# One transformer block with banded attention, gated linear attention and squared-ReLU MLP

A Trainium2 kernel in Tile, and a series of changes to it. Each change is traced through the code, then its result is given.

The kernel keeps 512 tokens on chip as [128, 512] tiles of one shared tag `u` in the ar pool and streams every weight unit in `UNITS` through wst. ScalarE and VectorE split each unit into a rounded part `hi` and a remainder `lo`, and `three` forms a product from three TensorE matmuls accumulated in a PSUM bank. Attention scores, softmax, the gated linear attention and all norms but the last are Python generators in `side`, which use the four sm banks. `run` calls `step()` after each piece of at most eight projection matmuls, and `step()` alternates between the first two generators, so this work is issued between pieces of the projections. Tile derives all waits from tile accesses and passes a slot on only when every accessor of its tile is done.

## The inputs

The reference program's inputs, by name, type and shape:

~~~text
x: float32 [1, 512, 1024]
p: float32 [1, 1, 512, 256]
ln1: float32 [1, 1024]
w_in: float32 [1, 1024, 9744]
w_a2: float32 [1, 16, 512]
b_a: float32 [1, 512]
gla_gn: float32 [1, 1024]
w_o_gla: float32 [1, 1024, 1024]
w_o_attn: float32 [1, 512, 1024]
w_out: float32 [1, 1024, 1024]
ln2: float32 [1, 1024]
w_mlp1: float32 [1, 1024, 4096]
w_mlp2: float32 [1, 4096, 1024]
ln3: float32 [1, 1024]
w_pp: float32 [1, 256, 1024]
w_pg: float32 [1, 1024, 1024]
rel_bias: float32 [32, 12]
ln_f: float32 [1024]
~~~

## The kernel

This version passes the check below.

~~~python
import math
from contextlib import ExitStack
import numpy as np
import concourse.bass as bass
import concourse.tile as tile
from concourse import mybir
from concourse._compat import with_exitstack
F32 = mybir.dt.float32
F32R = mybir.dt.float32r
I32 = mybir.dt.int32
AF = mybir.ActivationFunctionType
OP = mybir.AluOpType
AX = mybir.AxisListType
PSUM = bass.MemoryType.PSUM
DRAM = bass.MemoryType.DRAM
P = 128
T = 512
D = 1024
KC = D // P
EPS = 1e-6
NEG = -1e30
HD_SCALE = 128 ** -0.5
NS = 3
GQ, GK, GV, GR, GHA, ATT, GATE = 0, 512, 1024, 2048, 3072, 3088, 7696
def att_col(g, which):
    return ATT + (g * 3 + which) * 512
def weight_units():
    u = []
    def fm(name, src, col, n, row=0):
        for j in range(n):
            u.append((f"{name}.{j}", "fm", src, row, col + j * P))
    def tm(name, src, col):
        for i in range(4):
            u.append((f"{name}.{i}", "tm", src, i * 2 * P, col))
    fm("q1", "w_in", att_col(1, 0), 4)
    u = u[NS:]
    fm("k1", "w_in", att_col(1, 1), 4)
    fm("q2", "w_in", att_col(2, 0), 4)
    fm("k2", "w_in", att_col(2, 1), 4)
    tm("v1", "w_in", att_col(1, 2))
    tm("v2", "w_in", att_col(2, 2))
    fm("q0", "w_in", att_col(0, 0), 4)
    fm("k0", "w_in", att_col(0, 1), 4)
    tm("v0", "w_in", att_col(0, 2))
    fm("gq", "w_in", GQ, 4)
    fm("gk", "w_in", GK, 4)
    tm("gv0", "w_in", GV)
    tm("gv1", "w_in", GV + 512)
    fm("r", "w_in", GR, 8)
    for j in range(KC):
        u.append((f"gb.{j}", "fm", "w_in", 0, GATE + D + j * P))
        if j % 2 == 0:
            u.append((f"oa.{j // 2}", "half", "w_o_attn", 0, j * P))
    for j in range(KC):
        u.append((f"ga.{j}", "fm", "w_in", 0, GATE + j * P))
        u.append((f"og.{j}", "fm", "w_o_gla", 0, j * P))
    fm("wo", "w_out", 0, 8)
    fm("m10", "w_mlp1", 0, 8)
    for g in range(1, 5):
        if g < 4:
            fm(f"m1{g}", "w_mlp1", g * D, 8)
        fm(f"m2{g - 1}", "w_mlp2", 0, 8, row=(g - 1) * D)
    for j in range(2):
        u.append((f"pp{j}.0", "tm", "w_pp", 0, j * 512))
    for j in range(2):
        tm(f"pg{j}", "w_pg", j * 512)
    return u
UNITS = weight_units()
UNIT = {u[0]: i for i, u in enumerate(UNITS)}
C_LN1, C_LN2, C_LN3, C_BA, C_GN, C_N = 0, 8, 16, 24, 28, 36
W0, W12 = 384, 256
NU, NW, AHEAD, PIECE, WAYS = 72, 5, 3, 8, 2
@with_exitstack
def block_kernel(ctx, tc, xT, ws, pT, wts, wha, wa2, vec, lnf, rel, onehot, ident_d, mask_d, out):
    nc = tc.nc
    V, S, TE, SY, GP = nc.vector, nc.scalar, nc.tensor, nc.sync, nc.gpsimd
    const = ctx.enter_context(tc.tile_pool(name="const", bufs=1))
    wst = ctx.enter_context(tc.tile_pool(name="wst", bufs=2))
    wsp = ctx.enter_context(tc.tile_pool(name="wsp", bufs=NW))
    st = ctx.enter_context(tc.tile_pool(name="st", bufs=2))
    ar = ctx.enter_context(tc.tile_pool(name="ar", bufs=NU))
    mm = ctx.enter_context(tc.tile_pool(name="mm", bufs=4, space=PSUM))
    sm = ctx.enter_context(tc.tile_pool(name="sm", bufs=4, space=PSUM))
    dr = ctx.enter_context(tc.tile_pool(name="dr", bufs=1, space=DRAM))
    ctx.enter_context(tc.manual_schedule())
    def u32(name="u"):
        return ar.tile([P, T], F32, tag="u", name=name)
    def u32r(name="ur"):
        return ar.tile([P, T], F32R, tag="u", name=name)
    def mmt():
        return mm.tile([P, T], F32, tag="mm", name="mmt")
    def smt():
        return sm.tile([P, T], F32, tag="sm", name="smt")
    side = []
    def step():
        if side:
            g = side.pop(0)
            if next(g, "end") != "end":
                side.insert(min(WAYS - 1, len(side)), g)
    def drain():
        while side:
            step()
    ready = {}
    order = [0]
    def fetch(upto):
        while order[0] <= min(upto, len(UNITS) - 1):
            i = order[0]
            w = wst.tile([P, 1024], F32, tag="w", name="w")
            SY.dma_start(w, wts[i])
            hi = wsp.tile([P, 1024], F32R, tag="hi", name="hi")
            S.activation(hi, w, AF.Copy)
            lo = wsp.tile([P, 1024], F32R, tag="lo", name="lo")
            V.tensor_tensor(lo, w, hi.bitcast(F32), op=OP.subtract)
            ready[UNITS[i][0]] = (hi, lo)
            order[0] += 1
    def weight(name, ahead=AHEAD):
        fetch(UNIT[name] + ahead)
        return ready[name]
    def run(mms, n=PIECE):
        for i in range(0, len(mms), n):
            for o, l, r, a, b in mms[i:i + n]:
                TE.matmul(o, lhsT=l, rhs=r, start=a, stop=b)
            step()
    def three(ps, pairs):
        res, n = [], len(pairs)
        for i, ((lh, ll), (rh, rl)) in enumerate(pairs):
            res += [(ps, lh, rh, i == 0, False), (ps, lh, rl, False, False), (ps, ll, rh, False, i == n - 1)]
        return res
    def cols(t, c):
        return t[0][:, c], t[1][:, c]
    def fm(name, rhs, off=0, w=None):
        w = w or weight(name)
        ps = mmt()
        run(three(ps, [(cols(w, slice(off + i * P, off + (i + 1) * P)), rhs[i]) for i in range(len(rhs))]))
        return ps
    def tmaj(name, lhs, evac, cls=False):
        n = len(lhs) // 2
        for i in range(n):
            weight(f"{name}.{i}", 0)
        for tt in range(4):
            tok = slice(tt, T, 4) if cls else slice(tt * P, (tt + 1) * P)
            ps = mmt()
            mms = three(ps, [(cols(lhs[k], tok), cols(ready[f"{name}.{k // 2}"], slice((k % 2) * 512, (k % 2 + 1) * 512)))
                             for k in range(len(lhs))])
            if tt < 3:
                run(mms)
                fetch(UNIT[f"{name}.{n - 1}"] + max(0, tt + NW - n - 2))
            else:
                for i in range(n):
                    run(mms[6 * i:6 * i + 6])
                    fetch(UNIT[f"{name}.{n - 1}"] + NW - n + i)
            evac(tt, ps)
    def split(x, out=None):
        hi, lo = out or (u32r(), u32r())
        S.activation(hi, x, AF.Copy)
        V.tensor_tensor(lo, x, hi.bitcast(F32), op=OP.subtract)
        return hi, lo
    def split_scaled(x, col):
        hi, lo = u32r(), u32r()
        S.activation(hi, x, AF.Copy, scale=cv[:, col:col + 1])
        V.scalar_tensor_tensor(out=lo, in0=x, scalar=cv[:, col:col + 1], in1=hi.bitcast(F32),
                               op0=OP.mult, op1=OP.subtract)
        return hi, lo
    def rsqrt_mean(r, ss, n, inv):
        v = st.tile([P, n], F32, tag=f"rv{n}", name="rv")
        V.tensor_scalar(v, ss, inv, EPS, op0=OP.mult, op1=OP.add)
        GP.tensor_tensor(r, v, mh[:, 0:n], op=OP.pow)
    def sq_add(acc, x, first):
        if first:
            S.activation(acc, x, AF.Square)
        else:
            t = u32()
            S.activation(t, x, AF.Square)
            V.tensor_tensor(acc, acc, t, op=OP.add)
    def rms_tok(acc):
        ps = smt()
        for i in range(4):
            TE.matmul(ps[:, i:i + 1], lhsT=acc[:, i * P:(i + 1) * P], rhs=ones[:, 0:1], start=True, stop=True)
        r = const.tile([P, 4], F32, name="rtok", bufs=3)
        rsqrt_mean(r, ps[:, 0:4], 4, 1.0 / D)
        return r
    def rms_gen(acc, res):
        r = rms_tok(acc)
        dg = u32()
        V.tensor_tensor(dg.rearrange("p (a b) -> p a b", a=4), ident[:, None, :].to_broadcast([P, 4, P]),
                        r[:, :, None].to_broadcast([P, 4, P]), op=OP.mult)
        yield
        pb = smt()
        TE.matmul(pb, lhsT=ones, rhs=dg, start=True, stop=True)
        bc = const.tile([P, T], F32, tag="rstd", name="rstd", bufs=2)
        S.activation(bc, pb, AF.Copy)
        res += [r, bc, pb]
    cv = const.tile([P, C_N], F32, name="cv")
    SY.dma_start(cv, vec)
    xr, wr = [], []
    for k in range(KC):
        t = u32()
        SY.dma_start(t, xT[k * P:(k + 1) * P, :])
        xr.append(t)
        t = u32()
        SY.dma_start(t[:, 0:NS * P], ws[k])
        wr.append(t)
    ident = const.tile([P, P], F32, name="ident")
    SY.dma_start(ident, ident_d)
    whs = const.tile([P, KC, 32], F32, name="whs")
    SY.dma_start(whs, wha)
    ones = const.tile([P, P], F32, name="ones")
    GP.memset(ones, 1.0)
    mh = const.tile([P, 4], F32, name="mh")
    GP.memset(mh, -0.5)
    rst = u32()
    GP.memset(rst, 1.0)
    GP.memset(rst[:, ::64], 0.0)
    xsr = []
    acc = u32()
    q1ps = [mmt() for _ in range(NS)]
    for k in range(KC):
        xh, xl = split_scaled(xr[k], C_LN1 + k)
        xsr.append((xh, xl))
        hi, lo = u32r(), u32r()
        c = slice(0, NS * P)
        S.activation(hi[:, c], wr[k][:, c], AF.Copy)
        V.tensor_tensor(lo[:, c], wr[k][:, c], hi[:, c].bitcast(F32), op=OP.subtract)
        sq_add(acc, xr[k], k == 0)
        for i in range(NS):
            c = slice(i * P, (i + 1) * P)
            TE.matmul(q1ps[i], lhsT=hi[:, c], rhs=xh, start=k == 0, stop=False)
            TE.matmul(q1ps[i], lhsT=hi[:, c], rhs=xl, start=False, stop=False)
            TE.matmul(q1ps[i], lhsT=lo[:, c], rhs=xh, start=False, stop=k == KC - 1)
    fetch(0)
    norm1, low, zin = [], [], []
    rbs = const.tile([P, T], F32, name="rbs")
    rcls = const.tile([P, 4], F32, name="rcls")
    mask = const.tile([P, P], I32, name="mask")
    WB = W0 + 2 * W12
    bias0, bias12 = [], []
    def setup():
        yield from rms_gen(acc, norm1)
        S.activation(rbs, norm1[2], AF.Copy, scale=HD_SCALE)
        V.tensor_tensor(whs, whs, cv[:, C_LN1:C_LN1 + KC, None].to_broadcast([P, KC, 32]), op=OP.mult)
        r_dram = dr.tile([T], F32, name="r_dram")
        GP.dma_start(r_dram.rearrange("(b t) -> t b", t=P), norm1[0])
        GP.dma_start(rcls, r_dram.rearrange("(m c) -> m c", c=4))
        GP.dma_start(mask, mask_d)
        wa = u32()
        GP.dma_start(wa, wa2)
        ra = u32()
        V.memset(ra[0:33, 0:12], NEG)
        GP.dma_start(ra[0:32, 0:12], rel)
        ohs = []
        for o, w in ((0, W0), (W0, 2 * W12)):
            oh = u32()
            GP.dma_start(oh[0:33, 0:w], onehot[:, o:o + w])
            ohs.append(oh)
        yield
        pha = smt()
        for k in range(KC):
            j = 32 * (k % 4)
            TE.matmul(pha[j:j + 32, :], lhsT=whs[:, k, :], rhs=xr[k], start=k < 4, stop=k >= 4)
        ha = u32()
        V.tensor_tensor(ha, pha, norm1[1], op=OP.mult)
        yield
        zin.extend([split(wa), split(ha)])
        yield
        c_dram = dr.tile([4, WB], F32, name="c_dram")
        for g, (o, w) in enumerate(((0, W0), (W0, W12), (W0 + W12, W12))):
            pc = smt()
            oh = ohs[0] if g == 0 else ohs[1][:, (g - 1) * W12:g * W12]
            TE.matmul(pc[0:4, 0:w], lhsT=ra[0:33, 4 * g:4 * g + 4], rhs=oh[0:33, 0:w], start=True, stop=True)
            cs = u32()
            V.tensor_copy(cs[0:4, 0:w], pc[0:4, 0:w])
            GP.dma_start(c_dram[:, o:o + w], cs[0:4, 0:w])
            yield
        cb_dram = dr.tile([4, P, WB], F32, name="cb_dram")
        for h in range(4):
            GP.dma_start(cb_dram[h], c_dram[h:h + 1, :].to_broadcast([P, WB]))
        yield
        for h in range(4):
            base = cb_dram[h]
            def band(o, w):
                return bass.AP(tensor=base.tensor, offset=base.offset + o + 127, ap=[[WB - 1, P], [1, w]])
            bt = u32()
            bias0.append(bt[:, 0:256])
            bias12.append(bt[:, 256:512])
            GP.dma_start(bt[:, 0:256], band(0, 256))
            for g in (0, 1):
                GP.dma_start(bt[:, 256 + g * P:256 + (g + 1) * P], band(W0 + g * W12, P))
        yield
    def cm(ap):
        return ap.rearrange("p (m c) -> p c m", c=4)
    def c3(ap):
        return ap.rearrange("p (c m) -> p c m", c=4)
    def qk_evac(ps, rb, cls):
        o = u32()
        if cls:
            V.tensor_tensor(c3(o), cm(ps), cm(rb), op=OP.mult)
        else:
            V.tensor_tensor(o, ps, rb, op=OP.mult)
        return o
    def qk(name, rb, cls=False, j0=0):
        return [qk_evac(fm(f"{name}.{j}", xsr), rb, cls) for j in range(j0, 4)]
    def vproj(name, cls=False, parts=False):
        res = []
        def evac(tt, ps):
            sc = (rcls if cls else norm1[0])[:, tt:tt + 1]
            o = u32r() if parts else u32()
            S.activation(o, ps, AF.Copy, scale=sc)
            if parts:
                lo = u32r()
                V.scalar_tensor_tensor(out=lo, in0=ps, scalar=sc, in1=o.bitcast(F32), op0=OP.mult, op1=OP.subtract)
                o = (o, lo)
            res.append(o)
        tmaj(name, xsr, evac, cls)
        return res
    def softmax(ps, n0, bias, nm, sums, col, prob):
        p3 = ps.rearrange("p (a k) -> p a k", a=2)
        q3 = prob.rearrange("p (a k) -> p a k", a=2)
        if n0:
            for a, s in ((0, n0), (1, 0)):
                V.tensor_tensor(q3[:, a, s:], p3[:, a, s:], bias[:, s:], op=OP.add)
                V.tensor_reduce(nm[:, col + a:col + a + 1], q3[:, a, s:], axis=AX.X, op=OP.max, negate=True)
        else:
            V.tensor_tensor(q3, p3, bias[:, None, :].to_broadcast([P, 2, 256]), op=OP.add)
            V.tensor_reduce(nm[:, col:col + 2], q3, axis=AX.X, op=OP.max, negate=True)
        for a, s in ((0, n0), (1, 0)):
            S.activation(q3[:, a, s:], q3[:, a, s:], AF.Exp, bias=nm[:, col + a:col + a + 1],
                         accum_out=sums[:, col + a:col + a + 1])
    st12 = const.tile([P, 2, 16], F32, name="st12")
    st0 = const.tile([P, 2, 16], F32, name="st0")
    sn = const.tile([P, 2, 16], F32, name="sn")
    p12, p0 = [], []
    def scores12():
        for h in range(4):
            for cp in range(2):
                ps = smt()
                for a in range(2):
                    c = slice((2 * cp + a) * P, (2 * cp + a + 1) * P)
                    TE.matmul(ps[:, a * 256:a * 256 + P], lhsT=q1[h][:, c], rhs=k1[h][:, c], start=True, stop=True)
                    TE.matmul(ps[:, a * 256 + P:a * 256 + 256], lhsT=q2[h][:, c], rhs=k2[h][:, c],
                              start=True, stop=True)
                yield
                pr = u32()
                softmax(ps, 0, bias12[h], st12[:, 0, :], st12[:, 1, :], h * 4 + cp * 2, pr)
                p12.append(pr)
                yield
        s_dram = dr.tile([8, T], F32, name="s_dram")
        GP.dma_start(s_dram.rearrange("r (m c) -> m r c", c=4), st12.rearrange("p s (h c) -> p (s h) c", c=4))
        s_row = u32()
        GP.dma_start(s_row[0:32, 0:P], s_dram.rearrange("r (b t) -> (r b) t", b=4))
        for _ in range(6):
            yield
        pst = smt()
        TE.transpose(pst[:, 0:32], s_row[0:32, 0:P], ident[0:32, 0:32])
        yield
        V.tensor_copy(sn.rearrange("p a b -> p (a b)"), pst[:, 0:32])
    def scores0():
        for h in range(4):
            for bp in range(2):
                ps = smt()
                for a in range(2):
                    b = 2 * bp + a
                    lo = 0 if b else P
                    TE.matmul(ps[:, a * 256 + lo:a * 256 + 256], lhsT=q0[h][:, b * P:(b + 1) * P],
                              rhs=k0[h][:, (b - 1) * P + lo:(b + 1) * P], start=True, stop=True)
                yield
                pr = u32()
                softmax(ps, P if bp == 0 else 0, bias0[h], st0[:, 0, :], st0[:, 1, :], h * 4 + bp * 2, pr)
                p0.append(pr)
                yield
    cn0 = const.tile([P, 16], F32, name="cn0")
    cc = const.tile([P, 4, 4], F32, name="cc")
    def weights():
        def small(name):
            return st.tile([P, 16], F32, tag=name, name=name, bufs=1)
        nmx, e0, e1, e2, dn, cn1 = (small(n) for n in ("nmx", "e0", "e1", "e2", "dn", "cn1"))
        V.tensor_tensor(nmx, st0[:, 0, :], sn[:, 0, :], op=OP.min)
        V.tensor_tensor(e0, nmx, st0[:, 0, :], op=OP.subtract)
        V.tensor_tensor(e1, nmx, sn[:, 0, :], op=OP.subtract)
        S.activation(e0, e0, AF.Exp)
        S.activation(e1, e1, AF.Exp)
        yield
        V.tensor_tensor(e2, e0, st0[:, 1, :], op=OP.mult)
        V.tensor_tensor(dn, e1, sn[:, 1, :], op=OP.mult)
        V.tensor_tensor(dn, dn, e2, op=OP.add)
        V.reciprocal(dn, dn)
        V.tensor_tensor(cn0, e0, dn, op=OP.mult)
        V.tensor_tensor(cn1, e1, dn, op=OP.mult)
        yield
        pct = smt()
        TE.transpose(pct[0:16, 0:P], cn1, ident)
        ct = u32()
        V.tensor_copy(ct[0:16, 0:P], pct[0:16, 0:P])
        k_dram = dr.tile([4, T], F32, name="k_dram")
        GP.dma_start(k_dram.rearrange("h (b t) -> (h b) t", b=4), ct[0:16, 0:P])
        GP.dma_start(cc, k_dram.rearrange("h (m c) -> m h c", c=4))
        yield
    oa = [None] * 4
    def pv(h):
        hs = slice(h * P, (h + 1) * P)
        def scaled(pr, col, lo):
            for a in range(2):
                V.tensor_scalar(pr[:, a * 256 + lo[a]:a * 256 + 256], pr[:, a * 256 + lo[a]:a * 256 + 256],
                                col[a], None, op0=OP.mult)
        def ptrans(pr, lo):
            pt = smt()
            for i in range(lo[0] // P, 4):
                TE.transpose(pt[:, i * P:(i + 1) * P], pr[:, i * P:(i + 1) * P], ident)
            sb = u32()
            S.activation(sb[:, lo[0]:], pt[:, lo[0]:], AF.Copy)
            return sb
        los = [[P, 0], [0, 0], [0, 0], [0, 0]]
        prs = [p0[2 * h], p0[2 * h + 1], p12[2 * h], p12[2 * h + 1]]
        for i in range(2):
            scaled(prs[i], [cn0[:, h * 4 + i * 2 + a:h * 4 + i * 2 + a + 1] for a in range(2)], los[i])
        yield
        for i in range(2):
            scaled(prs[2 + i], [cc[:, h, i * 2 + a:i * 2 + a + 1] for a in range(2)], los[2 + i])
        sbs = []
        for i in range(4):
            sbs.append(ptrans(prs[i], los[i]))
            yield
        pu = smt()
        for b in range(4):
            sb, a = sbs[b // 2], b % 2
            o = pu[:, b * P:(b + 1) * P]
            TE.matmul(o, lhsT=v0[b][:, hs], rhs=sb[:, a * 256 + P:a * 256 + 256], start=True, stop=b == 0)
            if b:
                TE.matmul(o, lhsT=v0[b - 1][:, hs], rhs=sb[:, a * 256:a * 256 + P], start=False, stop=True)
        yield
        u0 = u32()
        S.activation(u0, pu, AF.Copy)
        pu = smt()
        for c in range(4):
            sb, a = sbs[2 + c // 2], c % 2
            o = pu[:, c * P:(c + 1) * P]
            TE.matmul(o, lhsT=v1[c][:, hs], rhs=sb[:, a * 256:a * 256 + P], start=True, stop=False)
            TE.matmul(o, lhsT=v2[c][:, hs], rhs=sb[:, a * 256 + P:a * 256 + 256], start=False, stop=True)
        yield
        V.tensor_tensor(cm(u0), c3(pu), cm(u0), op=OP.add)
        oa[h] = split(u0)
        yield
    gb_ = []
    def decay():
        for h in range(4):
            pz = smt()
            c = slice(h * P, (h + 1) * P)
            for o, l, r, a, b in three(pz, [(cols(zin[0], c), zin[1])]):
                TE.matmul(o, lhsT=l, rhs=r, start=a, stop=b)
            yield
            ba = cv[:, C_BA + h:C_BA + h + 1]
            t, la, b = u32(), u32(), u32()
            S.activation(t, pz, AF.Abs, bias=ba)
            V.tensor_scalar(la, pz, ba, 0.0, op0=OP.add, op1=OP.min)
            S.activation(t, t, AF.Exp, scale=-1.0)
            S.activation(t, t, AF.Ln, bias=1.0)
            yield
            V.tensor_tensor(la, la, t, op=OP.subtract)
            V.tensor_tensor_scan(b, rst, la, 0.0, op0=OP.mult, op1=OP.add)
            gb_.append(b)
            yield
    def v8(ap):
        return ap.rearrange("p (n c) -> p n c", c=64)
    gp_ = [None] * 4
    def gprep(h):
        b, q, k = gb_[h], gq[h], gk[h]
        b8 = v8(b)
        e, ex, ea = u32(), u32(), u32()
        ex8, ea8 = v8(ex), v8(ea)
        S.activation(e, b, AF.Exp, scale=1.0 / 16.0)
        V.tensor_tensor(ex8[:, 0::2, :], b8[:, 0::2, 63:64].to_broadcast([P, 4, 64]), b8[:, 0::2, :],
                        op=OP.subtract)
        V.tensor_tensor(ea8[:, 1::2, :], b8[:, 1::2, 63:64].to_broadcast([P, 4, 64]), b8[:, 1::2, :],
                        op=OP.subtract)
        yield
        S.activation(ex8[:, 0::2, :], ex8[:, 0::2, :], AF.Exp, scale=1.0 / 16.0)
        S.activation(ea8[:, 1::2, :], ea8[:, 1::2, :], AF.Exp, scale=1.0 / 16.0)
        dec = st.tile([P, 8], F32, tag=f"dec{h}", name="dec", bufs=1)
        V.tensor_copy(dec, e[:, 63::64])
        V.tensor_tensor(q, q, e, op=OP.mult)
        yield
        S.activation(ex8[:, 1::2, :], b8[:, 1::2, :], AF.Exp, scale=-1.0 / 16.0)
        S.activation(ea8[:, 0::2, :], b8[:, 0::2, :], AF.Exp, scale=-1.0 / 16.0)
        q8 = v8(q)
        qp = u32()
        qp8 = v8(qp)
        V.tensor_copy(qp8[:, 0::2, :], q8[:, 0::2, :])
        V.tensor_tensor(qp8[:, 1::2, :], q8[:, 1::2, :], dec[:, 0::2, None].to_broadcast([P, 4, 64]), op=OP.mult)
        yield
        kx, kp = u32(), u32()
        V.tensor_tensor(kx, k, ex, op=OP.mult)
        V.tensor_tensor(k, k, ea, op=OP.mult)
        yield
        kp8 = v8(kp)
        V.tensor_tensor(kp8[:, 0::2, :], v8(kx)[:, 0::2, :], dec[:, 1::2, None].to_broadcast([P, 4, 64]), op=OP.mult)
        V.tensor_copy(kp8[:, 1::2, :], v8(k)[:, 1::2, :])
        dab = st.tile([P, 4], F32, tag=f"dab{h}", name="dab", bufs=1)
        V.tensor_tensor(dab, dec[:, 0::2], dec[:, 1::2], op=OP.mult)
        gp_[h] = (q, k, kx, kp, qp, dab)
    og = [None] * KC
    def mm3(o, l, lc, r, start, stop):
        for i, (a, b) in enumerate(((0, 0), (0, 1), (1, 0))):
            TE.matmul(o, lhsT=l[a][:, lc], rhs=r[b], start=start and i == 0, stop=stop and i == 2)
    def gla(h):
        yield from gprep(h)
        q, k, kx, kp, qp, dab = gp_[h]
        at = u32()
        GP.memset(at, 0.0)
        vh = [cols(gv[h // 2][p], slice((h % 2) * 256, (h % 2 + 1) * 256)) for p in range(4)]
        pk = smt()
        for p in range(3):
            TE.transpose(pk[:, p * P:(p + 1) * P], kp[:, p * P:(p + 1) * P], ident)
        yield
        kt = (u32r(), u32r())
        kc = slice(0, 3 * P)
        S.activation(kt[0][:, kc], pk[:, kc], AF.Copy)
        V.tensor_tensor(kt[1][:, kc], pk[:, kc], kt[0][:, kc].bitcast(F32), op=OP.subtract)
        pa = smt()
        for p in range(4):
            TE.matmul(pa[:, p * P + 64:(p + 1) * P], lhsT=kx[:, p * P:(p + 1) * P],
                      rhs=q[:, p * P + 64:(p + 1) * P], start=True, stop=True)
            TE.matmul(pa[0:64, p * P:p * P + 64], lhsT=k[:, p * P:p * P + 64],
                      rhs=q[:, p * P:p * P + 64], start=True, stop=True)
        yield
        at3, pa3 = (t.rearrange("p (a b) -> p a b", a=4) for t in (at, pa))
        V.copy_predicated(at3[0:64, :, 0:64], mask[0:64, None, 0:64].to_broadcast([64, 4, 64]), pa3[0:64, :, 0:64])
        S.activation(at3[0:64, :, 64:P], pa3[0:64, :, 64:P], AF.Copy)
        V.copy_predicated(at3[64:P, :, 64:P], mask[64:P, None, 64:P].to_broadcast([64, 4, 64]), pa3[64:P, :, 64:P])
        atr = split(at)
        s, ss = None, [None]
        for ps_ in ((0, 1), (2,)):
            pu = smt()
            for p in ps_:
                mm3(pu[:, (p % 2) * 256:(p % 2 + 1) * 256], kt, slice(p * P, (p + 1) * P), vh[p], True, True)
            if 0 in ps_:
                qps = split(qp)
            yield
            for p in ps_:
                up = pu[:, (p % 2) * 256:(p % 2 + 1) * 256]
                sb = u32()
                if p == 0:
                    V.tensor_copy(sb[:, 0:256], up)
                else:
                    V.scalar_tensor_tensor(out=sb[:, 0:256], in0=s[:, 0:256], scalar=dab[:, p:p + 1], in1=up,
                                           op0=OP.mult, op1=OP.add)
                s = sb
                sr = u32r()
                S.activation(sr[:, 0:256], s[:, 0:256], AF.Copy)
                V.tensor_tensor(sr[:, 256:512], s[:, 0:256], sr[:, 0:256].bitcast(F32), op=OP.subtract)
                ss.append((sr[:, 0:256], sr[:, 256:512]))
        ons = []
        for half in range(2):
            po = smt()
            for a in range(2):
                p = 2 * half + a
                c = slice(p * P, (p + 1) * P)
                o = po[:, a * 256:(a + 1) * 256]
                mm3(o, atr, c, vh[p], True, p == 0)
                if p:
                    mm3(o, qps, c, ss[p], False, True)
            yield
            sq = st.tile([P, 2], F32, tag="gsq", name="gsq", bufs=4)
            r = st.tile([P, 2], F32, tag="grs", name="grs", bufs=4)
            on = u32()
            for a in range(2):
                S.activation(on[:, a * 256:(a + 1) * 256], po[:, a * 256:(a + 1) * 256], AF.Square,
                             accum_out=sq[:, a:a + 1])
            rsqrt_mean(r, sq, 2, 1.0 / 256.0)
            yield
            for a in range(2):
                S.activation(on[:, a * 256:(a + 1) * 256], po[:, a * 256:(a + 1) * 256], AF.Copy,
                             scale=r[:, a:a + 1])
            ons.append(on)
        yield
        for f in range(2):
            pts = smt()
            for p in range(4):
                TE.transpose(pts[:, p * P:(p + 1) * P],
                             ons[p // 2][:, (p % 2) * 256 + f * P:(p % 2) * 256 + (f + 1) * P], ident)
            yield
            j = 2 * h + f
            V.scalar_tensor_tensor(out=rg[j], in0=pts, scalar=cv[:, C_GN + j:C_GN + j + 1], in1=rg[j],
                                   op0=OP.mult, op1=OP.mult)
            og[j] = split(rg[j])
    side.append(setup())
    q1t = fm("q1.3", xsr)
    rbc = norm1[1]
    q1 = [qk_evac(p, rbs, True) for p in q1ps + [q1t]]
    k1 = qk("k1", rbc, True)
    q2 = qk("q2", rbs, True)
    k2 = qk("k2", rbc, True)
    drain()
    side.append(scores12())
    v1 = vproj("v1", True)
    v2 = vproj("v2", True)
    q0 = qk("q0", rbs)
    side.append(decay())
    k0 = qk("k0", rbc)
    drain()
    side.append(scores0())
    v0 = vproj("v0")
    gq = qk("gq", rbs)
    drain()
    side.append(weights())
    gk = qk("gk", rbc)
    drain()
    side.extend(pv(h) for h in range(4))
    gv = [vproj("gv0", parts=True)]
    gv.append(vproj("gv1", parts=True))
    side.extend(gla(h) for h in range(4))
    def gate(name, j):
        pg = fm(f"{name}.{j}", xsr)
        g = u32()
        V.tensor_tensor(g, pg, rbc, op=OP.mult)
        return g
    rg = []
    for j in range(KC):
        g = gate("r", j)
        s = u32()
        S.activation(s, g, AF.Sigmoid)
        V.tensor_tensor(g, g, s, op=OP.mult)
        rg.append(g)
    tb = []
    for j in range(KC):
        g = gate("gb", j)
        S.activation(g, g, AF.Sigmoid)
        py = fm(None, oa, (j % 2) * 512, weight(f"oa.{j // 2}"))
        V.tensor_tensor(g, py, g, op=OP.mult)
        tb.append(g)
    drain()
    mix = []
    for j in range(KC):
        g = gate("ga", j)
        S.activation(g, g, AF.Sigmoid)
        py = fm(f"og.{j}", og)
        V.tensor_tensor(g, py, g, op=OP.mult)
        V.tensor_tensor(tb[j], tb[j], g, op=OP.add)
        mix.append(split(tb[j]))
    xx = []
    for j in range(KC):
        t = u32()
        GP.dma_start(t, xT[j * P:(j + 1) * P, :])
        xx.append(t)
    x1s, acc1, norm2 = [], u32(), []
    for j in range(KC):
        ps = fm(f"wo.{j}", mix)
        V.tensor_tensor(xx[j], xx[j], ps, op=OP.add)
        x1s.append(split_scaled(xx[j], C_LN2 + j))
        sq_add(acc1, xx[j], j == 0)
    side.append(rms_gen(acc1, norm2))
    acts, x2s, acc2 = {}, [], u32()
    def mlp1(g):
        acts[g] = []
        for j in range(8):
            ps = fm(f"m1{g}.{j}", x1s)
            if g == 0 and j == 0:
                drain()
            hh = u32()
            V.scalar_tensor_tensor(out=hh, in0=ps, scalar=0.0, in1=norm2[1], op0=OP.max, op1=OP.mult)
            S.activation(hh, hh, AF.Square)
            acts[g].append(split(hh))
    def mlp2(g, last=False):
        for j in range(8):
            ps = fm(f"m2{g}.{j}", acts[g])
            V.tensor_tensor(xx[j], xx[j], ps, op=OP.add)
            if last:
                x2s.append(split_scaled(xx[j], C_LN3 + j))
                sq_add(acc2, xx[j], j == 0)
        del acts[g]
    mlp1(0)
    for g in range(1, 4):
        mlp1(g)
        mlp2(g - 1)
    pt = []
    for k in range(2):
        t = u32()
        GP.dma_start(t, pT[k * P:(k + 1) * P, :])
        pt.append(split(t))
    lnb = [u32(), u32()]
    for g in range(2):
        GP.dma_start(lnb[g], lnf[:, g * 512:(g + 1) * 512].to_broadcast([P, 512]))
    mlp2(3, True)
    pps = []
    def evac_pp(tt, ps):
        t = u32()
        S.activation(t, ps, AF.Copy)
        pps.append(t)
    x2t, rt3 = [], []
    def to_tokens():
        yield
        rt3.append(rms_tok(acc2))
        yield
        for g in range(2):
            for tt in range(4):
                ps = smt()
                for i in range(4):
                    TE.transpose(ps[:, i * P:(i + 1) * P], xx[4 * g + i][:, tt * P:(tt + 1) * P], ident)
                t = u32()
                S.activation(t, ps, AF.Copy)
                x2t.append(t)
                yield
    side.append(to_tokens())
    for g in range(2):
        tmaj(f"pp{g}", pt, evac_pp)
    ss2 = const.tile([P, 8], F32, name="ss2")
    def evac_pg(g):
        def evac(tt, ps):
            if len(x2t) < 8:
                drain()
            i = 4 * g + tt
            sg = u32()
            S.activation(sg, ps, AF.Sigmoid, scale=rt3[0][:, tt:tt + 1])
            V.tensor_tensor(sg, sg, pps[i], op=OP.mult)
            V.tensor_tensor(x2t[i], x2t[i], sg, op=OP.add)
            S.activation(sg, x2t[i], AF.Square, accum_out=ss2[:, i:i + 1])
            if g == 0:
                return
            v = st.tile([P, 1], F32, tag="fv", name="fv")
            r = st.tile([P, 1], F32, tag="fr", name="fr")
            V.tensor_tensor(v, ss2[:, tt:tt + 1], ss2[:, i:i + 1], op=OP.add)
            rsqrt_mean(r, v, 1, 1.0 / D)
            for f in range(2):
                o = u32()
                V.scalar_tensor_tensor(out=o, in0=x2t[4 * f + tt], scalar=r, in1=lnb[f],
                                       op0=OP.mult, op1=OP.mult)
                SY.dma_start(out[tt * P:(tt + 1) * P, f * 512:(f + 1) * 512], o)
        return evac
    for g in range(2):
        tmaj(f"pg{g}", x2s, evac_pg(g))
def _bucket(n):
    max_exact = 16
    nf = np.maximum(n, 1).astype(np.float32)
    large = max_exact + (np.log(nf / max_exact) / np.log(2048 / max_exact) * 16).astype(np.int32)
    large = np.minimum(large, 31)
    return np.where(n < max_exact, n, large).astype(np.int32)
def _onehot():
    o = np.zeros((33, W0 + 2 * W12), np.float32)
    j = np.arange(W0)
    d = 255 - j
    row = np.where((d >= 0) & (d <= 128), _bucket(np.maximum(d, 0)), 32)
    o[row, j] = 1.0
    j = np.arange(W12)
    d = 127 - j
    b4 = _bucket(np.maximum(d, 0) * 4)
    o[np.where(d >= 0, b4, 32), W0 + j] = 1.0
    o[np.where((d >= 0) & (d % 4 == 0), b4, 32), W0 + W12 + j] = 1.0
    return o
def _layout(inputs):
    f = {k: np.asarray(v) for k, v in inputs.items()}
    src = {k: f[k][0] for k in ("w_in", "w_o_gla", "w_o_attn", "w_out", "w_mlp1", "w_mlp2", "w_pp", "w_pg")}
    wts = np.empty((len(UNITS), P, 1024), np.float32)
    for i, (_, kind, s, r, c) in enumerate(UNITS):
        w = src[s]
        if kind == "fm":
            a = w[r:r + D, c:c + P].reshape(8, P, P).transpose(1, 0, 2)
        elif kind == "tm":
            a = w[r:r + 2 * P, c:c + 512].reshape(2, P, 512).transpose(1, 0, 2)
        else:
            a = w[:, c:c + 256].reshape(4, P, 2, P).transpose(1, 2, 0, 3)
        wts[i] = a.reshape(P, 1024)
    wha = np.zeros((P, KC, 32), np.float32)
    wha[:, :, :16] = src["w_in"][:, GHA:GHA + 16].reshape(KC, P, 16).transpose(1, 0, 2)
    wa2 = np.zeros((P, T), np.float32)
    for i in range(4):
        wa2[32 * i:32 * i + 16] = f["w_a2"][0]
    vec = np.concatenate([v.reshape(-1, P).T for v in (f["ln1"][0], f["ln2"][0], f["ln3"][0],
                                                       f["b_a"][0], f["gla_gn"][0])], axis=1)
    c = att_col(1, 0)
    start = src["w_in"][:, c:c + NS * P].reshape(KC, P, NS * P)
    return {
        "xT": np.ascontiguousarray(f["x"][0].T),
        "ws": np.ascontiguousarray(start),
        "pT": np.ascontiguousarray(f["p"][0, 0].T),
        "wts": wts,
        "wha": wha,
        "wa2": wa2,
        "vec": np.ascontiguousarray(vec),
        "lnf": f["ln_f"].reshape(1, D),
        "rel": np.ascontiguousarray(f["rel_bias"]),
        "onehot": _onehot(),
        "ident": np.eye(P, dtype=np.float32),
        "mask": np.triu(np.ones((P, P), np.int32)),
    }
def kernel(**inputs):
    import concourse.bacc as _bacc
    from concourse.bass_utils import run_bass_kernel_spmd as _run
    nc = _bacc.Bacc("TRN2", target_bir_lowering=False, num_devices=1)
    arrays, args = {}, []
    for name, a in _layout(inputs).items():
        arrays[f"in_{name}_dram"] = a
        args.append(nc.dram_tensor(f"in_{name}_dram", a.shape, mybir.dt.from_np(a.dtype), kind="ExternalInput").ap())
    args.append(nc.dram_tensor("out_0_dram", (T, D), F32, kind="ExternalOutput").ap())
    with tile.TileContext(nc) as tc:
        block_kernel(tc, *args)
    r = _run(nc, [arrays], core_ids=[0])
    return np.ascontiguousarray(r.results[0]["out_0_dram"])[None]
~~~

## The check

Each version is built for the chip and then run in the instruction-level simulator with its race detector on. The run must end, and the outputs must be finite and agree with the reference within bounds. A version can fail by a data race (a PSUM bank conflict among them), a semaphore race, a deadlock, NaN or inf, wrong values, a read of memory that it has not written, or a refusal by the build. The simulator fills memory that was never written with NaN and refuses most reads of bytes that still belong to an earlier tile. Tile gives a tile its slot at its first write; tiles of one tag take their slots in the order in which the code first writes them, while other ready work may be reordered; a deadlock over slots is found when the kernel is built.

## Change 1, to the kernel above

~~~diff
--- before.py
+++ after.py
@@ -521,32 +521,36 @@
             TE.matmul(pa[0:64, p * P:p * P + 64], lhsT=k[:, p * P:p * P + 64],
                       rhs=q[:, p * P:p * P + 64], start=True, stop=True)
         yield
+        kt = (u32r(), u32r())
+        kc = slice(0, 3 * P)
+        S.activation(kt[0][:, kc], pk[:, kc], AF.Copy)
+        V.tensor_tensor(kt[1][:, kc], pk[:, kc], kt[0][:, kc].bitcast(F32), op=OP.subtract)
         at3, pa3 = (t.rearrange("p (a b) -> p a b", a=4) for t in (at, pa))
         V.copy_predicated(at3[0:64, :, 0:64], mask[0:64, None, 0:64].to_broadcast([64, 4, 64]), pa3[0:64, :, 0:64])
         S.activation(at3[0:64, :, 64:P], pa3[0:64, :, 64:P], AF.Copy)
         V.copy_predicated(at3[64:P, :, 64:P], mask[64:P, None, 64:P].to_broadcast([64, 4, 64]), pa3[64:P, :, 64:P])
         atr = split(at)
+        yield
+        pus = [smt(), smt()]
+        pu = [pus[0][:, 0:256], pus[0][:, 256:512], pus[1][:, 0:256]]
+        for p in range(3):
+            mm3(pu[p], kt, slice(p * P, (p + 1) * P), vh[p], True, True)
+        qps = split(qp)
+        yield
         s, ss = None, [None]
-        for ps_ in ((0, 1), (2,)):
-            pu = smt()
-            for p in ps_:
-                mm3(pu[:, (p % 2) * 256:(p % 2 + 1) * 256], kt, slice(p * P, (p + 1) * P), vh[p], True, True)
-            if 0 in ps_:
-                qps = split(qp)
-            yield
-            for p in ps_:
-                up = pu[:, (p % 2) * 256:(p % 2 + 1) * 256]
-                sb = u32()
-                if p == 0:
-                    V.tensor_copy(sb[:, 0:256], up)
-                else:
-                    V.scalar_tensor_tensor(out=sb[:, 0:256], in0=s[:, 0:256], scalar=dab[:, p:p + 1], in1=up,
-                                           op0=OP.mult, op1=OP.add)
-                s = sb
-                sr = u32r()
-                S.activation(sr[:, 0:256], s[:, 0:256], AF.Copy)
-                V.tensor_tensor(sr[:, 256:512], s[:, 0:256], sr[:, 0:256].bitcast(F32), op=OP.subtract)
-                ss.append((sr[:, 0:256], sr[:, 256:512]))
+        for p in range(3):
+            sb = u32()
+            if p == 0:
+                V.tensor_copy(sb[:, 0:256], pu[0])
+            else:
+                V.scalar_tensor_tensor(out=sb[:, 0:256], in0=s[:, 0:256], scalar=dab[:, p:p + 1], in1=pu[p],
+                                       op0=OP.mult, op1=OP.add)
+            s = sb
+            sr = u32r()
+            S.activation(sr[:, 0:256], s[:, 0:256], AF.Copy)
+            V.tensor_tensor(sr[:, 256:512], s[:, 0:256], sr[:, 0:256].bitcast(F32), op=OP.subtract)
+            ss.append((sr[:, 0:256], sr[:, 256:512]))
+        yield
         ons = []
         for half in range(2):
             po = smt()
@@ -558,8 +562,8 @@
                 if p:
                     mm3(o, qps, c, ss[p], False, True)
             yield
-            sq = st.tile([P, 2], F32, tag="gsq", name="gsq", bufs=4)
-            r = st.tile([P, 2], F32, tag="grs", name="grs", bufs=4)
+            sq = st.tile([P, 2], F32, tag="gsq", name="gsq")
+            r = st.tile([P, 2], F32, tag="grs", name="grs")
             on = u32()
             for a in range(2):
                 S.activation(on[:, a * 256:(a + 1) * 256], po[:, a * 256:(a + 1) * 256], AF.Square,
~~~

In gla, the change makes kt a second time from pk after the pa yield, forms all three state products in two pus tiles before the state scan, and gives gsq and grs the st pool's two buffers. Two things are to be checked: whether the four sm slots cover pk, pa and pus of two interleaved gla generators, and whether each grs tile keeps r until its last read.

`step()` puts a generator back at index `min(WAYS - 1, len(side))`, never above 1, so two `gla` generators are open at once. One writes `pk` before a yield and `pa` before the next. The stretch after that reads both for the last time, `pk` in the second `kt` pair and `pa` in the second `copy_predicated`. The two `pus` tiles are first written a yield later and read out by the state scan. `po` and `pts` are held singly. That is at most two sm tiles per generator and four for both, in four slots. `pu[0]` and `pu[1]` share a bank; a starting matmul clears bits there, not data (the Trainium skill, "PSUM — Partial Sum Buffer").

`rsqrt_mean` reads `sq` and writes `r` in one stretch. After the next yield the copies with `scale=r[:, a:a + 1]` read `r`, and only then does that generator reach a new `grs` tile. One live `r` per generator makes two, for two buffers, and Tile passes a slot on only when every accessor of its tile is done, so every `r` stays until its copies have read it.

Verdict: it passes the check.

Result: the version passed the check.

## Change 2, on top of change 1

~~~diff
--- before.py
+++ after.py
@@ -69,14 +69,14 @@
 UNIT = {u[0]: i for i, u in enumerate(UNITS)}
 C_LN1, C_LN2, C_LN3, C_BA, C_GN, C_N = 0, 8, 16, 24, 28, 36
 W0, W12 = 384, 256
-NU, NW, AHEAD, PIECE, WAYS = 72, 5, 3, 8, 2
+NU, AHEAD, PIECE, WAYS = 70, 3, 8, 2
 @with_exitstack
 def block_kernel(ctx, tc, xT, ws, pT, wts, wha, wa2, vec, lnf, rel, onehot, ident_d, mask_d, out):
     nc = tc.nc
     V, S, TE, SY, GP = nc.vector, nc.scalar, nc.tensor, nc.sync, nc.gpsimd
     const = ctx.enter_context(tc.tile_pool(name="const", bufs=1))
-    wst = ctx.enter_context(tc.tile_pool(name="wst", bufs=2))
-    wsp = ctx.enter_context(tc.tile_pool(name="wsp", bufs=NW))
+    wst = ctx.enter_context(tc.tile_pool(name="wst", bufs=3))
+    wsp = ctx.enter_context(tc.tile_pool(name="wsp", bufs=5))
     st = ctx.enter_context(tc.tile_pool(name="st", bufs=2))
     ar = ctx.enter_context(tc.tile_pool(name="ar", bufs=NU))
     mm = ctx.enter_context(tc.tile_pool(name="mm", bufs=4, space=PSUM))
@@ -140,16 +140,12 @@
         for tt in range(4):
             tok = slice(tt, T, 4) if cls else slice(tt * P, (tt + 1) * P)
             ps = mmt()
-            mms = three(ps, [(cols(lhs[k], tok), cols(ready[f"{name}.{k // 2}"], slice((k % 2) * 512, (k % 2 + 1) * 512)))
-                             for k in range(len(lhs))])
-            if tt < 3:
-                run(mms)
-                fetch(UNIT[f"{name}.{n - 1}"] + max(0, tt + NW - n - 2))
-            else:
-                for i in range(n):
-                    run(mms[6 * i:6 * i + 6])
-                    fetch(UNIT[f"{name}.{n - 1}"] + NW - n + i)
+            run(three(ps, [(cols(lhs[k], tok), cols(ready[f"{name}.{k // 2}"], slice((k % 2) * 512, (k % 2 + 1) * 512)))
+                           for k in range(len(lhs))]))
             evac(tt, ps)
+            if tt == 2:
+                fetch(UNIT[f"{name}.{n - 1}"] + 1)
+        fetch(UNIT[f"{name}.{n - 1}"] + AHEAD)
     def split(x, out=None):
         hi, lo = out or (u32r(), u32r())
         S.activation(hi, x, AF.Copy)
@@ -496,24 +492,27 @@
         dab = st.tile([P, 4], F32, tag=f"dab{h}", name="dab", bufs=1)
         V.tensor_tensor(dab, dec[:, 0::2], dec[:, 1::2], op=OP.mult)
         gp_[h] = (q, k, kx, kp, qp, dab)
+        yield
     og = [None] * KC
     def mm3(o, l, lc, r, start, stop):
         for i, (a, b) in enumerate(((0, 0), (0, 1), (1, 0))):
             TE.matmul(o, lhsT=l[a][:, lc], rhs=r[b], start=start and i == 0, stop=stop and i == 2)
     def gla(h):
-        yield from gprep(h)
         q, k, kx, kp, qp, dab = gp_[h]
         at = u32()
         GP.memset(at, 0.0)
-        vh = [cols(gv[h // 2][p], slice((h % 2) * 256, (h % 2 + 1) * 256)) for p in range(4)]
+        vh = []
+        for p in range(4):
+            vv = u32r()
+            src = gv[h // 2][p][:, (h % 2) * 256:(h % 2 + 1) * 256]
+            S.activation(vv[:, 0:256], src, AF.Copy)
+            V.tensor_tensor(vv[:, 256:512], src, vv[:, 0:256].bitcast(F32), op=OP.subtract)
+            vh.append((vv[:, 0:256], vv[:, 256:512]))
+            if p % 2:
+                yield
         pk = smt()
         for p in range(3):
             TE.transpose(pk[:, p * P:(p + 1) * P], kp[:, p * P:(p + 1) * P], ident)
-        yield
-        kt = (u32r(), u32r())
-        kc = slice(0, 3 * P)
-        S.activation(kt[0][:, kc], pk[:, kc], AF.Copy)
-        V.tensor_tensor(kt[1][:, kc], pk[:, kc], kt[0][:, kc].bitcast(F32), op=OP.subtract)
         pa = smt()
         for p in range(4):
             TE.matmul(pa[:, p * P + 64:(p + 1) * P], lhsT=kx[:, p * P:(p + 1) * P],
@@ -562,8 +561,8 @@
                 if p:
                     mm3(o, qps, c, ss[p], False, True)
             yield
-            sq = st.tile([P, 2], F32, tag="gsq", name="gsq")
-            r = st.tile([P, 2], F32, tag="grs", name="grs")
+            sq = st.tile([P, 2], F32, tag="gsq", name="gsq", bufs=4)
+            r = st.tile([P, 2], F32, tag="grs", name="grs", bufs=4)
             on = u32()
             for a in range(2):
                 S.activation(on[:, a * 256:(a + 1) * 256], po[:, a * 256:(a + 1) * 256], AF.Square,
@@ -608,9 +607,9 @@
     gk = qk("gk", rbc)
     drain()
     side.extend(pv(h) for h in range(4))
-    gv = [vproj("gv0", parts=True)]
-    gv.append(vproj("gv1", parts=True))
-    side.extend(gla(h) for h in range(4))
+    gv = [vproj("gv0")]
+    side.extend(gprep(h) for h in range(4))
+    gv.append(vproj("gv1"))
     def gate(name, j):
         pg = fm(f"{name}.{j}", xsr)
         g = u32()
@@ -623,6 +622,8 @@
         S.activation(s, g, AF.Sigmoid)
         V.tensor_tensor(g, g, s, op=OP.mult)
         rg.append(g)
+        if j == 0:
+            side.extend(gla(h) for h in range(4))
     tb = []
     for j in range(KC):
         g = gate("gb", j)
~~~

The change simplifies tmaj's fetching, sets NU to 70 and wst to three buffers, runs gprep as separate generators, splits gv per head inside gla, and drops the first kt pair. Two things are to be checked: whether the 70 ar slots can serve four heads' gprep results plus two gla generators' vv, kt and state tiles, and whether gp_[h] is set before gla(h) reads it.

At `gla(0)`'s first call 16 `xsr`, 8 `oa`, 8 of `gv`, 8 `rg`, all 20 `gprep` results and 2 `tb` make 62; the `at` and `vv` tiles and the third `g` bring this to 70, as `gla(1)`'s splits free `gv[0]`. In the fifth `gb` pass, outside the two open generators, the ar slots hold 16 `xsr`, 8 `oa`, 8 `rg`, 4 of `gv[1]`, 10 for prepared heads 2 and 3, and 4 `tb`: 50. With `kt` freed, `gla(0)` holds `atr`, `qps` and four `vv`, 8 tiles; its scan peaks at 12, and `gla(1)`'s 8 make 70. The scan leaves 11, and the next `g` makes 70 again.

`gla(1)`'s first `sb` must wait. The first `po` matmuls of `gla(0)` read only written tiles and find two free sm slots, and TensorE does not stop for VectorE (the Trainium skill, "Trainium Architecture — The Big Picture"). They free two `vv` and one `sr`, enough up to `gla(1)`'s third `sb`; its own first `po`, whose `sr` is written, then frees three.

`gp_[h]` is set before `gprep(h)`'s last yield. Four `pv` of 9 calls and four `gprep` of 6 stand ahead of `gla(0)` in `side`, two advancing at a time, so all are exhausted at its first call.

Verdict: it passes the check.

Result: the version passed the check.

## Change 3, to the kernel above

~~~diff
--- before.py
+++ after.py
@@ -558,8 +558,8 @@
                 if p:
                     mm3(o, qps, c, ss[p], False, True)
             yield
-            sq = st.tile([P, 2], F32, tag="gsq", name="gsq", bufs=4)
-            r = st.tile([P, 2], F32, tag="grs", name="grs", bufs=4)
+            sq = st.tile([P, 2], F32, tag="gsq", name="gsq")
+            r = st.tile([P, 2], F32, tag="grs", name="grs")
             on = u32()
             for a in range(2):
                 S.activation(on[:, a * 256:(a + 1) * 256], po[:, a * 256:(a + 1) * 256], AF.Square,
@@ -570,17 +570,19 @@
                 S.activation(on[:, a * 256:(a + 1) * 256], po[:, a * 256:(a + 1) * 256], AF.Copy,
                              scale=r[:, a:a + 1])
             ons.append(on)
+            yield
+        pts = [smt(), smt()]
+        for p in range(4):
+            for f in range(2):
+                TE.transpose(pts[f][:, p * P:(p + 1) * P],
+                             ons[p // 2][:, (p % 2) * 256 + f * P:(p % 2) * 256 + (f + 1) * P], ident)
         yield
         for f in range(2):
-            pts = smt()
-            for p in range(4):
-                TE.transpose(pts[:, p * P:(p + 1) * P],
-                             ons[p // 2][:, (p % 2) * 256 + f * P:(p % 2) * 256 + (f + 1) * P], ident)
-            yield
             j = 2 * h + f
-            V.scalar_tensor_tensor(out=rg[j], in0=pts, scalar=cv[:, C_GN + j:C_GN + j + 1], in1=rg[j],
+            V.scalar_tensor_tensor(out=rg[j], in0=pts[f], scalar=cv[:, C_GN + j:C_GN + j + 1], in1=rg[j],
                                    op0=OP.mult, op1=OP.mult)
             og[j] = split(rg[j])
+            yield
     side.append(setup())
     q1t = fm("q1.3", xsr)
     rbc = norm1[1]
~~~

In gla, the change transposes both output halves into two pts tiles held together, adds yields around them, and gives gsq and grs the st pool's two buffers. Two things are to be checked: whether two buffers of gsq and grs suffice for two interleaved gla generators across the added yields, and whether the four sm slots cover both generators' pts pairs and any po still unread.

`rsqrt_mean` reads `sq` and writes `r` in the stretch that fills `sq`. The copies with `scale=r[:, a:a + 1]` read `r` in the next stretch, and the first added yield stands after `ons.append(on)`, behind those copies. A generator reaches its second `gsq` and `grs` tiles only past that yield. `step()` puts a generator back at index 1 at most, so two are open, each with one live `r`: two tiles in two buffers.

In sm, `pk` is read by `kt` before `pa` is written, `pa` by the `copy_predicated` lines before `pu`, and each `pu` by the scan before the next `pu` or `po` is written. A `po` is read out by its scaling copies before the added yield, so a generator that writes `pts[0]` and `pts[1]` has no `po` left. It holds two tiles there and one or none elsewhere. With both generators between the transposes and `og[j]` the two pairs take four tiles, for four slots; with the other at its `po` the count is three.

Verdict: it passes the check.

Result: the version passed the check.

## Change 4, on top of change 2

~~~diff
--- before.py
+++ after.py
@@ -69,14 +69,14 @@
 UNIT = {u[0]: i for i, u in enumerate(UNITS)}
 C_LN1, C_LN2, C_LN3, C_BA, C_GN, C_N = 0, 8, 16, 24, 28, 36
 W0, W12 = 384, 256
-NU, AHEAD, PIECE, WAYS = 70, 3, 8, 2
+NU, NW, AHEAD, PIECE, WAYS = 72, 5, 3, 8, 2
 @with_exitstack
 def block_kernel(ctx, tc, xT, ws, pT, wts, wha, wa2, vec, lnf, rel, onehot, ident_d, mask_d, out):
     nc = tc.nc
     V, S, TE, SY, GP = nc.vector, nc.scalar, nc.tensor, nc.sync, nc.gpsimd
     const = ctx.enter_context(tc.tile_pool(name="const", bufs=1))
-    wst = ctx.enter_context(tc.tile_pool(name="wst", bufs=3))
-    wsp = ctx.enter_context(tc.tile_pool(name="wsp", bufs=5))
+    wst = ctx.enter_context(tc.tile_pool(name="wst", bufs=2))
+    wsp = ctx.enter_context(tc.tile_pool(name="wsp", bufs=NW))
     st = ctx.enter_context(tc.tile_pool(name="st", bufs=2))
     ar = ctx.enter_context(tc.tile_pool(name="ar", bufs=NU))
     mm = ctx.enter_context(tc.tile_pool(name="mm", bufs=4, space=PSUM))
@@ -295,16 +295,11 @@
         return o
     def qk(name, rb, cls=False, j0=0):
         return [qk_evac(fm(f"{name}.{j}", xsr), rb, cls) for j in range(j0, 4)]
-    def vproj(name, cls=False, parts=False):
+    def vproj(name, cls=False):
         res = []
         def evac(tt, ps):
-            sc = (rcls if cls else norm1[0])[:, tt:tt + 1]
-            o = u32r() if parts else u32()
-            S.activation(o, ps, AF.Copy, scale=sc)
-            if parts:
-                lo = u32r()
-                V.scalar_tensor_tensor(out=lo, in0=ps, scalar=sc, in1=o.bitcast(F32), op0=OP.mult, op1=OP.subtract)
-                o = (o, lo)
+            o = u32()
+            S.activation(o, ps, AF.Copy, scale=(rcls if cls else norm1[0])[:, tt:tt + 1])
             res.append(o)
         tmaj(name, xsr, evac, cls)
         return res
@@ -415,24 +410,23 @@
         for i in range(4):
             sbs.append(ptrans(prs[i], los[i]))
             yield
-        pu = smt()
+        pu0, pu1 = smt(), smt()
         for b in range(4):
             sb, a = sbs[b // 2], b % 2
-            o = pu[:, b * P:(b + 1) * P]
+            o = pu0[:, b * P:(b + 1) * P]
             TE.matmul(o, lhsT=v0[b][:, hs], rhs=sb[:, a * 256 + P:a * 256 + 256], start=True, stop=b == 0)
             if b:
                 TE.matmul(o, lhsT=v0[b - 1][:, hs], rhs=sb[:, a * 256:a * 256 + P], start=False, stop=True)
-        yield
         u0 = u32()
-        S.activation(u0, pu, AF.Copy)
-        pu = smt()
+        S.activation(u0, pu0, AF.Copy)
+        yield
         for c in range(4):
             sb, a = sbs[2 + c // 2], c % 2
-            o = pu[:, c * P:(c + 1) * P]
+            o = pu1[:, c * P:(c + 1) * P]
             TE.matmul(o, lhsT=v1[c][:, hs], rhs=sb[:, a * 256:a * 256 + P], start=True, stop=False)
             TE.matmul(o, lhsT=v2[c][:, hs], rhs=sb[:, a * 256 + P:a * 256 + 256], start=False, stop=True)
         yield
-        V.tensor_tensor(cm(u0), c3(pu), cm(u0), op=OP.add)
+        V.tensor_tensor(cm(u0), c3(pu1), cm(u0), op=OP.add)
         oa[h] = split(u0)
         yield
     gb_ = []
@@ -561,8 +555,8 @@
                 if p:
                     mm3(o, qps, c, ss[p], False, True)
             yield
-            sq = st.tile([P, 2], F32, tag="gsq", name="gsq", bufs=4)
-            r = st.tile([P, 2], F32, tag="grs", name="grs", bufs=4)
+            sq = st.tile([P, 2], F32, tag="gsq", name="gsq")
+            r = st.tile([P, 2], F32, tag="grs", name="grs")
             on = u32()
             for a in range(2):
                 S.activation(on[:, a * 256:(a + 1) * 256], po[:, a * 256:(a + 1) * 256], AF.Square,
@@ -573,17 +567,19 @@
                 S.activation(on[:, a * 256:(a + 1) * 256], po[:, a * 256:(a + 1) * 256], AF.Copy,
                              scale=r[:, a:a + 1])
             ons.append(on)
+            yield
+        pts = [smt(), smt()]
+        for p in range(4):
+            for f in range(2):
+                TE.transpose(pts[f][:, p * P:(p + 1) * P],
+                             ons[p // 2][:, (p % 2) * 256 + f * P:(p % 2) * 256 + (f + 1) * P], ident)
         yield
         for f in range(2):
-            pts = smt()
-            for p in range(4):
-                TE.transpose(pts[:, p * P:(p + 1) * P],
-                             ons[p // 2][:, (p % 2) * 256 + f * P:(p % 2) * 256 + (f + 1) * P], ident)
-            yield
             j = 2 * h + f
-            V.scalar_tensor_tensor(out=rg[j], in0=pts, scalar=cv[:, C_GN + j:C_GN + j + 1], in1=rg[j],
+            V.scalar_tensor_tensor(out=rg[j], in0=pts[f], scalar=cv[:, C_GN + j:C_GN + j + 1], in1=rg[j],
                                    op0=OP.mult, op1=OP.mult)
             og[j] = split(rg[j])
+            yield
     side.append(setup())
     q1t = fm("q1.3", xsr)
     rbc = norm1[1]
~~~

The change sets NU to 72 and wst to two buffers, removes vproj's parts option, names pv's accumulators pu0 and pu1, holds two pts tiles in gla, and halves gsq and grs. Two things are to be checked: whether the four sm slots cover the pts pairs of two interleaved gla generators, and whether the 72 ar slots suffice with the yields added before po and pts.

`step()` reinserts at index 1 at most, so two `gla` generators are open. Within one, `pk` and `pa` are written in one stretch and read out in the next, and so are the two `pus` tiles. Each `po` is alone and is read by its scaling copies before the added yield; then `pts` holds two until `og[j]`. Two sm tiles per generator make at most four, in four slots.

In ar, 16 `xsr`, 8 `oa`, 8 `rg`, 4 of `gv[1]` and 10 for heads 2 and 3 make 46. When `gla(1)` begins its scan, 5 `tb`, 11 in `gla(0)` and 8 in `gla(1)` bring this to 70. Its first `sb` and `sr` fill 72, and the second `sb` waits. The first `po` matmuls of `gla(0)` need only written tiles and a free sm slot, so they run as ready work and free two `vv` and an `sr`; the scan then peaks at 71. Across the added yield each generator keeps 8 tiles and an `on`; 46 + 6 `tb` + 18 is 70.

Verdict: it passes the check.

Result: the version passed the check.

## Change 5, on top of change 1

~~~diff
--- before.py
+++ after.py
@@ -299,16 +299,11 @@
         return o
     def qk(name, rb, cls=False, j0=0):
         return [qk_evac(fm(f"{name}.{j}", xsr), rb, cls) for j in range(j0, 4)]
-    def vproj(name, cls=False, parts=False):
+    def vproj(name, cls=False):
         res = []
         def evac(tt, ps):
-            sc = (rcls if cls else norm1[0])[:, tt:tt + 1]
-            o = u32r() if parts else u32()
-            S.activation(o, ps, AF.Copy, scale=sc)
-            if parts:
-                lo = u32r()
-                V.scalar_tensor_tensor(out=lo, in0=ps, scalar=sc, in1=o.bitcast(F32), op0=OP.mult, op1=OP.subtract)
-                o = (o, lo)
+            o = u32()
+            S.activation(o, ps, AF.Copy, scale=(rcls if cls else norm1[0])[:, tt:tt + 1])
             res.append(o)
         tmaj(name, xsr, evac, cls)
         return res
@@ -419,24 +414,23 @@
         for i in range(4):
             sbs.append(ptrans(prs[i], los[i]))
             yield
-        pu = smt()
+        pu0, pu1 = smt(), smt()
         for b in range(4):
             sb, a = sbs[b // 2], b % 2
-            o = pu[:, b * P:(b + 1) * P]
+            o = pu0[:, b * P:(b + 1) * P]
             TE.matmul(o, lhsT=v0[b][:, hs], rhs=sb[:, a * 256 + P:a * 256 + 256], start=True, stop=b == 0)
             if b:
                 TE.matmul(o, lhsT=v0[b - 1][:, hs], rhs=sb[:, a * 256:a * 256 + P], start=False, stop=True)
-        yield
         u0 = u32()
-        S.activation(u0, pu, AF.Copy)
-        pu = smt()
+        S.activation(u0, pu0, AF.Copy)
+        yield
         for c in range(4):
             sb, a = sbs[2 + c // 2], c % 2
-            o = pu[:, c * P:(c + 1) * P]
+            o = pu1[:, c * P:(c + 1) * P]
             TE.matmul(o, lhsT=v1[c][:, hs], rhs=sb[:, a * 256:a * 256 + P], start=True, stop=False)
             TE.matmul(o, lhsT=v2[c][:, hs], rhs=sb[:, a * 256 + P:a * 256 + 256], start=False, stop=True)
         yield
-        V.tensor_tensor(cm(u0), c3(pu), cm(u0), op=OP.add)
+        V.tensor_tensor(cm(u0), c3(pu1), cm(u0), op=OP.add)
         oa[h] = split(u0)
         yield
     gb_ = []
@@ -496,24 +490,27 @@
         dab = st.tile([P, 4], F32, tag=f"dab{h}", name="dab", bufs=1)
         V.tensor_tensor(dab, dec[:, 0::2], dec[:, 1::2], op=OP.mult)
         gp_[h] = (q, k, kx, kp, qp, dab)
+        yield
     og = [None] * KC
     def mm3(o, l, lc, r, start, stop):
         for i, (a, b) in enumerate(((0, 0), (0, 1), (1, 0))):
             TE.matmul(o, lhsT=l[a][:, lc], rhs=r[b], start=start and i == 0, stop=stop and i == 2)
     def gla(h):
-        yield from gprep(h)
         q, k, kx, kp, qp, dab = gp_[h]
         at = u32()
         GP.memset(at, 0.0)
-        vh = [cols(gv[h // 2][p], slice((h % 2) * 256, (h % 2 + 1) * 256)) for p in range(4)]
+        vh = []
+        for p in range(4):
+            vv = u32r()
+            src = gv[h // 2][p][:, (h % 2) * 256:(h % 2 + 1) * 256]
+            S.activation(vv[:, 0:256], src, AF.Copy)
+            V.tensor_tensor(vv[:, 256:512], src, vv[:, 0:256].bitcast(F32), op=OP.subtract)
+            vh.append((vv[:, 0:256], vv[:, 256:512]))
+            if p % 2:
+                yield
         pk = smt()
         for p in range(3):
             TE.transpose(pk[:, p * P:(p + 1) * P], kp[:, p * P:(p + 1) * P], ident)
-        yield
-        kt = (u32r(), u32r())
-        kc = slice(0, 3 * P)
-        S.activation(kt[0][:, kc], pk[:, kc], AF.Copy)
-        V.tensor_tensor(kt[1][:, kc], pk[:, kc], kt[0][:, kc].bitcast(F32), op=OP.subtract)
         pa = smt()
         for p in range(4):
             TE.matmul(pa[:, p * P + 64:(p + 1) * P], lhsT=kx[:, p * P:(p + 1) * P],
@@ -574,17 +571,19 @@
                 S.activation(on[:, a * 256:(a + 1) * 256], po[:, a * 256:(a + 1) * 256], AF.Copy,
                              scale=r[:, a:a + 1])
             ons.append(on)
+            yield
+        pts = [smt(), smt()]
+        for p in range(4):
+            for f in range(2):
+                TE.transpose(pts[f][:, p * P:(p + 1) * P],
+                             ons[p // 2][:, (p % 2) * 256 + f * P:(p % 2) * 256 + (f + 1) * P], ident)
         yield
         for f in range(2):
-            pts = smt()
-            for p in range(4):
-                TE.transpose(pts[:, p * P:(p + 1) * P],
-                             ons[p // 2][:, (p % 2) * 256 + f * P:(p % 2) * 256 + (f + 1) * P], ident)
-            yield
             j = 2 * h + f
-            V.scalar_tensor_tensor(out=rg[j], in0=pts, scalar=cv[:, C_GN + j:C_GN + j + 1], in1=rg[j],
+            V.scalar_tensor_tensor(out=rg[j], in0=pts[f], scalar=cv[:, C_GN + j:C_GN + j + 1], in1=rg[j],
                                    op0=OP.mult, op1=OP.mult)
             og[j] = split(rg[j])
+            yield
     side.append(setup())
     q1t = fm("q1.3", xsr)
     rbc = norm1[1]
@@ -608,9 +607,9 @@
     gk = qk("gk", rbc)
     drain()
     side.extend(pv(h) for h in range(4))
-    gv = [vproj("gv0", parts=True)]
-    gv.append(vproj("gv1", parts=True))
-    side.extend(gla(h) for h in range(4))
+    gv = [vproj("gv0")]
+    side.extend(gprep(h) for h in range(4))
+    gv.append(vproj("gv1"))
     def gate(name, j):
         pg = fm(f"{name}.{j}", xsr)
         g = u32()
@@ -623,6 +622,8 @@
         S.activation(s, g, AF.Sigmoid)
         V.tensor_tensor(g, g, s, op=OP.mult)
         rg.append(g)
+        if j == 0:
+            side.extend(gla(h) for h in range(4))
     tb = []
     for j in range(KC):
         g = gate("gb", j)
~~~

The change runs gprep as separate generators, splits gv per head inside gla, writes pk and pa in one step, holds two pts tiles, and names pv's accumulators pu0 and pu1. Two things are to be checked: whether the four sm slots cover pk, pa, pus and pts of two interleaved gla generators, and whether the 72 ar slots suffice with all four heads' gprep results live.

`step()` reinserts at index 1 at most, so two `gla` generators are open. `pk` and `pa` are written in one stretch, and the next reads both out through `kt` and the `copy_predicated` lines. The two `pus` tiles come a yield later and are read by the scan. A `po` is alone and is read by its scaling copies before the added yield, and `pts` holds two until `og[j]`. Two tiles per generator never exceed the four sm slots.

With four heads prepared, ar holds 16 `xsr`, 8 `oa`, 8 of `gv`, 8 `rg`, 20 `gprep` results and 2 `tb`: 62. The `at` and `vv` tiles and the third `g` raise this to 70, as `gla(1)`'s splits free `gv[0]`. When `gla(1)` begins its scan, heads 2 and 3 keep 10 and the total is 46 + 4 `tb` + 11 + 8 = 69. Its third `sb` would be the 73rd tile and waits. The first `po` matmuls of `gla(0)` need only written tiles and a free sm slot, so they run as ready work and free two `vv` and an `sr`.

Verdict: it passes the check.

Result: the version passed the check.

## Change 6, to the kernel above

~~~diff
--- before.py
+++ after.py
@@ -75,8 +75,8 @@
     nc = tc.nc
     V, S, TE, SY, GP = nc.vector, nc.scalar, nc.tensor, nc.sync, nc.gpsimd
     const = ctx.enter_context(tc.tile_pool(name="const", bufs=1))
-    wst = ctx.enter_context(tc.tile_pool(name="wst", bufs=2))
-    wsp = ctx.enter_context(tc.tile_pool(name="wsp", bufs=NW))
+    wst = ctx.enter_context(tc.tile_pool(name="wst", bufs=3))
+    wsp = ctx.enter_context(tc.tile_pool(name="wsp", bufs=5))
     st = ctx.enter_context(tc.tile_pool(name="st", bufs=2))
     ar = ctx.enter_context(tc.tile_pool(name="ar", bufs=NU))
     mm = ctx.enter_context(tc.tile_pool(name="mm", bufs=4, space=PSUM))
@@ -140,16 +140,12 @@
         for tt in range(4):
             tok = slice(tt, T, 4) if cls else slice(tt * P, (tt + 1) * P)
             ps = mmt()
-            mms = three(ps, [(cols(lhs[k], tok), cols(ready[f"{name}.{k // 2}"], slice((k % 2) * 512, (k % 2 + 1) * 512)))
-                             for k in range(len(lhs))])
-            if tt < 3:
-                run(mms)
-                fetch(UNIT[f"{name}.{n - 1}"] + max(0, tt + NW - n - 2))
-            else:
-                for i in range(n):
-                    run(mms[6 * i:6 * i + 6])
-                    fetch(UNIT[f"{name}.{n - 1}"] + NW - n + i)
+            run(three(ps, [(cols(lhs[k], tok), cols(ready[f"{name}.{k // 2}"], slice((k % 2) * 512, (k % 2 + 1) * 512)))
+                           for k in range(len(lhs))]))
             evac(tt, ps)
+            if tt == 2:
+                fetch(UNIT[f"{name}.{n - 1}"] + 1)
+        fetch(UNIT[f"{name}.{n - 1}"] + AHEAD)
     def split(x, out=None):
         hi, lo = out or (u32r(), u32r())
         S.activation(hi, x, AF.Copy)
~~~

The change gives wst a third buffer with NU still 72, and has tmaj fetch one unit ahead after its third token tile and AHEAD units ahead after its last. Two things are to be checked: whether the pools with three wst buffers fit in the usable SBUF of a partition, and whether the five wsp slots cover every weight unit tmaj still reads when fetch writes new ones.

ar takes 72 × 2 KiB = 144 KiB, wst 3 × 4 = 12 KiB, and wsp 5 × 4 KiB for each of `hi` and `lo`, 40 KiB: 196 KiB. In const, two `rstd` and `rbs` take 6 KiB, `whs` 1 KiB, and `ident`, `ones` and `mask` 1.5 KiB. The small tiles of const and st add about 2 KiB when padded to 32 bytes. The sum is near 206.5 KiB, and the Trainium skill's page "SBUF — State Buffer" gives about 208 KiB usable, so the third buffer fits.

A full `tmaj` reads four units, m to m+3, in every `tt`. They occupy four slots; after the third token tile `fetch(UNIT[f"{name}.{n - 1}"] + 1)` writes m+4 into the fifth. The last token tile still finds all four. The closing `fetch` with `AHEAD` stands after that tile's matmuls, so m+5 and m+6 reuse freed slots and three units are held. The next `fm` or `tmaj` asks for m+7, which makes four. The five slots are never exceeded.

Verdict: it passes the check.

Result: the version passed the check.
